# A change to a kernel

A Trainium2 kernel in raw Bass. Each change is traced through the code before it is run; then its result is given, and at the end why.

## The inputs

From the reference program:

~~~python
D_MODEL = 1024
BATCH = 1
SEQ = 256
DEPTH = 2
RET_HEADS = 4
RET_DK = 64
RET_DV = 64
RET_CHUNK = 128
ROPE_BASE = 10000.0
RWKV_HEADS = 6
RWKV_HEAD = 64
RWKV_W = RWKV_HEADS * RWKV_HEAD
DECAY_LORA = 64
AAA_LORA = 64
GATE_LORA = 128
RWKV_GN_EPS = 64e-5
GLA_HEADS = 4
GLA_DK = 48
GLA_DV = 96
GLA_GATE_LORA = 16
GLA_GATE_NORMALIZER = 16.0
GLA_CHUNK = 64
D_MIX = RET_HEADS * RET_DV + RWKV_W + GLA_HEADS * GLA_DV
PEER_HEADS = 8
PEER_NKEYS = 128
PEER_NEXPERTS = PEER_NKEYS * PEER_NKEYS
PEER_QDIM = 256
PEER_QHALF = PEER_QDIM // 2
PEER_TOPK = 16
PEER_BLOCK = 128
NORM_EPS = 1e-6
HEAD_NORM_EPS = 1e-5
RET_SIZES = (RET_HEADS * RET_DK, RET_HEADS * RET_DK, RET_HEADS * RET_DV, RET_HEADS * RET_DV)
RWKV_SIZES = (RWKV_W, RWKV_W, RWKV_W, DECAY_LORA, AAA_LORA, GATE_LORA)
GLA_SIZES = (GLA_HEADS * GLA_DK, GLA_HEADS * GLA_DK, GLA_HEADS * GLA_DV, GLA_GATE_LORA, GLA_HEADS * GLA_DV)
GROUP_SIZES = (sum(RET_SIZES), sum(RWKV_SIZES), sum(GLA_SIZES))
def setup_inputs(seed: int = 0) -> dict:
    key = jax.random.key(seed)
    ks = iter(jax.random.split(key, 32))
    nrm = lambda shape, scale: jax.random.normal(next(ks), shape, jnp.float32) * scale
    L = DEPTH
    return {
        "x": nrm((BATCH, SEQ, D_MODEL), 1.0),
        "norm_mix": 1.0 + nrm((L, D_MODEL), 0.02),
        "norm_ffn": 1.0 + nrm((L, D_MODEL), 0.02),
        "norm_final": 1.0 + nrm((D_MODEL,), 0.02),
        "w_in": nrm((L, D_MODEL, D_IN), D_MODEL ** -0.5),
        "w_out": nrm((L, D_MIX, D_MODEL), D_MIX ** -0.5),
        "rwkv_mu": jax.random.uniform(next(ks), (L, sum(RWKV_SIZES)), jnp.float32),
        "rwkv_w_up": nrm((L, DECAY_LORA, RWKV_W), 0.5 * DECAY_LORA ** -0.5),
        "rwkv_w_bias": jax.random.uniform(next(ks), (L, RWKV_W), jnp.float32, -6.0, 1.0),
        "rwkv_a_up": nrm((L, AAA_LORA, RWKV_W), AAA_LORA ** -0.5),
        "rwkv_a_bias": nrm((L, RWKV_W), 0.5),
        "rwkv_g_up": nrm((L, GATE_LORA, RWKV_W), GATE_LORA ** -0.5),
        "rwkv_k_k": 0.85 + nrm((L, RWKV_W), 0.1),
        "rwkv_k_a": 1.0 + nrm((L, RWKV_W), 0.1),
        "rwkv_r_k": nrm((L, RWKV_HEADS, RWKV_HEAD), 0.1),
        "rwkv_ln_w": 1.0 + nrm((L, RWKV_W), 0.02),
        "rwkv_ln_b": nrm((L, RWKV_W), 0.02),
        "gla_gk_up": nrm((L, GLA_GATE_LORA, GLA_HEADS * GLA_DK), GLA_GATE_LORA ** -0.5),
        "gla_gk_bias": nrm((L, GLA_HEADS * GLA_DK), 0.5),
        "gla_norm_w": 1.0 + nrm((L, GLA_HEADS * GLA_DV), 0.02),
        "peer_w_q": nrm((L, D_MODEL, PEER_HEADS * PEER_QDIM), D_MODEL ** -0.5),
        "peer_sub_keys": nrm((L, PEER_HEADS, 2, PEER_NKEYS, PEER_QHALF), PEER_QHALF ** -0.5),
        "peer_u": nrm((L, PEER_NEXPERTS, D_MODEL), D_MODEL ** -0.5),
        "peer_v": nrm((L, PEER_NEXPERTS, D_MODEL), PEER_TOPK ** -0.5),
    }
def setup_inputs(seed=0):
    import zlib
    import numpy as np
    out = dict(_drawn_inputs(seed))
    spreads = {}
    factors = {'norm_final': 9.046,
     'rwkv_ln_w': 2.903,
     'rwkv_ln_b': 3.049,
     'gla_norm_w': 2.971,
     'norm_ffn': 3.118}
    for name, (base, spread) in spreads.items():
        noise = np.random.default_rng([zlib.crc32(name.encode()), seed]).standard_normal(out[name].shape)
        drawn = base * np.exp(spread * noise) if base else spread * noise
        out[name] = __import__('jax').numpy.asarray(drawn.astype(out[name].dtype))
    for name, factor in factors.items():
        out[name] = (out[name] * factor).astype(out[name].dtype)
    return out
~~~

## The kernel

This version passes the check below. Parts that the changes do not touch are left out, as marked.

~~~python
from contextlib import ExitStack
import numpy as np
import concourse.bass as bass
from concourse import mybir
F32 = mybir.dt.float32
F32R = mybir.dt.float32r
U32 = mybir.dt.uint32
F16 = mybir.dt.float16
I32 = mybir.dt.int32
ALU = mybir.AluOpType
ACT = mybir.ActivationFunctionType
AX = mybir.AxisListType
P = 128
S = 256
NT = S // P
D = 1024
DC = D // P
L = 2
NH = 6
# ... lines 20 to 23 left out
N_IN = 15
N_CH = 8
N_OUT = 4
OUT_CHUNKS = [0, 1, 5, 6, 7, 2, 3, 4]
N_EARLY = 5
PH, TOPK, NKEYS = 8, 16, 128
NEG = -3.0e38
N_BODY, EXP_BODY, FREE, QB = 32, 7, 9, 10
N_QUAD = S // 4
ONES = 5
LATE = 4 * QB
SCRATCH = 75
# ... lines 36 to 46 stand in the diff
NC = sum(CAND_ROWS)
ROW_AT = np.concatenate([[0], np.cumsum(CAND_ROWS)[:-1]])
C_MIX, C_FFN, C_MU, C_WB, C_AB, C_KK, C_KA, C_RK, C_GB = 0, 8, 16, 27, 30, 33, 36, 39, 42
N_COLS = 44
W_WA, W_G, W_GK = 0, 384, 768
N_SMALL = 1024
K_ID, K_IOTA = 0, 128
N_CONST = 256
# ... lines 55 to 64 left out
def trunk(nc, x_in, w_in, w_out, cols, small, rows, norm_final, w_q, keys, u_t, v_t, const, xconst, out):
    with ExitStack() as ctx:
# ... lines 67 to 69 left out
        def sem(name, per_layer=True):
            s = ctx.enter_context(nc.semaphore(name))
            if per_layer:
                layer_sems.append(s)
            return s
        X = sb("x_res", [P, NT, D])
        HT = sb("h_t", [P, DC, S])
        HTH = sb("h_t_hi", [P, DC, S], F32R)
        HTL = sb("h_t_lo", [P, DC, S], F32R)
        RING = sb("w_ring", [P, 2, 2048])
        EH = sb("expert_hi", [P, 4, 512], F32R)
        EL = sb("expert_lo", [P, 4, 512], F32R)
        AH = sb("act_hi", [P, 2, S], F32R)
        AL = sb("act_lo", [P, 2, S], F32R)
        KONST = sb("const_sb", [P, N_CONST])
        ROWC = sb("row_consts", [P, 2, TOPK])
        COLS = sb("cols_sb", [P, N_COLS])
# ... lines 87 to 90 left out
        HOTX = sb("hot_extra", [P, 1024])
        STAT = sb("stat", [P, 96])
        BIGW = 128 * S
        BIG = sb("big", [P, BIGW])
        PS = ctx.enter_context(nc.psum_tensor("ps", [P, 8, 512], F32))
        ident = KONST[:, K_ID:K_ID + 128]
        iota = KONST[:, K_IOTA:K_IOTA + 128]
        used = [0]
        def big(n):
            a = used[0]
            used[0] += n
            assert used[0] <= BIGW, used[0]
            return BIG[:, a:a + n]
        XC = big(N_XCONST)
        HN = big(NT * D).rearrange("p (t d) -> p t d", t=NT)
# ... lines 106 to 142 left out
        GACC = BIG[:, decays:decays + 1536].rearrange("p (t h n) -> p t h n", t=3, h=GH)
        RSQ = HOTX[:, 0:512].rearrange("p (t n) -> p t n", t=NT)
        GSQ = GX.rearrange("p s b n -> p (s b n)")[:, 0:768].rearrange("p (t n) -> p t n", t=NT)
        XB = TT.rearrange("p u n -> p (u n)")[:, 0:768].rearrange("p (k n) -> p k n", k=NT)
# ... lines 147 to 154 stand in the diff
        assert used[0] % S == 0
        STAGE1 = used[0] // S
        VAL = big(32 * 16).rearrange("p (u n) -> p u n", u=32)
        IDX = big(32 * 16).rearrange("p (u n) -> p u n", u=32)
# ... lines 159 to 161 left out
        ROWKEY = big(256).rearrange("p (u n) -> p u n", u=16)
        ht_flat = HT[:, :, :].rearrange("p c n -> p (c n)")
        TOPV, POS, PICK, GATE, I1F, I2F, PICKI, COLN = (ht_flat[:, 256 * i:256 * (i + 1)].rearrange("p (u n) -> p u n", u=16) for i in range(8))
        ACTS = BIG[:, :].rearrange("p (e t) -> p e t", t=S)
# ... lines 166 to 183 stand in the diff
        cum_ready, exp_ready = sem("cum_ready"), sem("exp_ready")
# ... lines 185 to 205 left out
        rwkv_affine = sem("rwkv_affine")
# ... lines 207 to 215 stand in the diff
        uring = [sem("u0_landed"), sem("u1_landed")]
        u_lo_pool = sem("u_lo_pool")
        u_hi, u_lo, u_done, u_act = sem("u_hi"), sem("u_lo"), sem("u_done"), sem("u_act")
        stage1_done, ones_ready, u_mul = sem("stage1_done"), sem("ones_ready"), sem("u_mul")
# ... lines 220 to 226 stand in the diff
            return w_lo, 4 * i + m + 1
# ... lines 228 to 240 stand in the diff
            if m in D_MANY:
                return u_lo, 2 * (FREE - 1) + 6 * (j - FREE) + D_MANY.index(m) + 1
            return u_lo_pool, 8 + 6 * (FREE - 1) + 2 * (j - FREE) + P_FEW.index(m) + 1
        block = ctx.enter_context(nc.Block())
        early = layer_sems[:layer_sems.index(sc_out) + 1]
        @block.sync
# ... lines 247 to 269 stand in the diff
                        sp.wait_ge(*u_lows_made(4 * i + 2, j - 1, few))
                        sp.wait_ge(*u_lows_made(4 * i + 3, j - 1, few))
                        sp.dma_start(RING[:, i, :], u_t[l, 2 * j + i]).then_inc(uring[i], 16)
                for i in range(2):
                    sp.wait_ge(u_lo_pool, 4 * i + 4)
                    sp.dma_start(RING[:, i, :], u_t[l, 2 + i]).then_inc(uring[i], 16)
# ... lines 276 to 279 left out
                sp.wait_ge(passed, 4)
                for s in early:
                    sp.sem_clear(s)
                for i in range(2):
                    sp.wait_ge(*u_lows_made(4 * i + 2, N_BODY - 1, False))
                    sp.wait_ge(*u_lows_made(4 * i + 3, N_BODY - 1, False))
                    sp.dma_start(RING[:, i, :], v_t[l, i]).then_inc(vring[i], 16)
                with sp.Fori(1, 32) as j:
# ... lines 288 to 296 stand in the diff
                        sp.sem_clear(s)
                sp.sem_inc(go, 1)
            sp.dma_start(FROW, norm_final.partition_broadcast(P)).then_inc(final_row, 16)
            for t in range(NT):
                sp.wait_ge(y_ready, t + 1)
                sp.dma_start(out[0, t * P:(t + 1) * P, :], YOUT[:, t, :]).then_inc(stored, 16)
            sp.wait_ge(stored, 16 * NT)
# ... lines 304 to 317 stand in the diff
                    w_lo_m = EL[:, m, :].rearrange("p (c n) -> p c n", c=4)
# ... lines 319 to 324 stand in the diff
                    mm.then_inc(w_done, 1)
            def split_rows(i, bank, half):
                for t in range(NT) if half is None else [half]:
                    o = PS[:, bank, t * 256:(t + 1) * 256]
                    for m in range(4):
                        pe.wait_ge(*lows_made(i, m))
                        w_hi_m = EH[:, m, :].rearrange("p (c n) -> p c n", c=2)
                        w_lo_m = EL[:, m, :].rearrange("p (c n) -> p c n", c=2)
                        for c in range(2):
                            d = 2 * m + c
                            h_hi, h_lo = HTH[:, d, t * P:(t + 1) * P], HTL[:, d, t * P:(t + 1) * P]
                            pe.matmul(o, h_hi, w_hi_m[:, c, :], start=d == 0, stop=False)
                            pe.matmul(o, h_hi, w_lo_m[:, c, :], start=False, stop=False)
                            mm = pe.matmul(o, h_lo, w_hi_m[:, c, :], start=False, stop=d == DC - 1)
                        if t == NT - 1:
                            mm.then_inc(w_done, 1)
# ... lines 341 to 362 stand in the diff
                for c in range(CT):
# ... lines 364 to 558 left out
            def out_product(i, t, f):
                n = N_IN + i // 2
                pe.wait_ge(ring_landed[n % 2], 16 * (n // 2))
                w = RING[:, n % 2, :].rearrange("p (c n) -> p c n", c=2)
                return pe.matmul(PS[:, 4 + 2 * t + f, :], OT[:, i, t * P:(t + 1) * P], w[:, i % 2, f * 512:(f + 1) * 512],
                                 start=i == 0, stop=i == DC - 1, skip_group_check=True)
            def out_group_used(g):
                pe.wait_ge(res_done, g + 1)
                pe.sem_inc(ring_free, 1)
            def project_out():
                pe.wait_ge(chunk_o_out, 2)
                for i in range(N_EARLY):
# ... lines 571 to 573 left out
                    if i in (1, 3):
                        mm.then_inc(res_done, 1)
                        out_group_used(i // 2)
# ... lines 577 to 616 stand in the diff
                            pe.wait_ge(sc_out, m + 1)
# ... lines 618 to 624 stand in the diff
                pe.wait_ge(sel_ready, 1)
                for i, src in enumerate((I1F, I2F, GATE)):
# ... lines 627 to 629 left out
            def u_half(m, j, few):
# ... lines 631 to 644 left out
                w_hi = EH[:, m % 4, :].rearrange("p (c n) -> p c n", c=4)
                w_lo = EL[:, m % 4, :].rearrange("p (c n) -> p c n", c=4)
# ... lines 647 to 666 left out
            def v_half(m, j, first):
                e, f = m // 2, m % 2
                pe.wait_ge(v_lo, 8 * j + m + 1)
                pe.wait_ge(a_lo, 4 * j + e + 1)
                for t in range(NT):
                    o = PS[:, 2 * t + f, :]
                    a_hi_t, a_lo_t = AH[:, e % 2, t * P:(t + 1) * P], AL[:, e % 2, t * P:(t + 1) * P]
                    start = first and e == 0
                    pe.matmul(o, a_hi_t, EH[:, m % 4, :], start=start, stop=False, skip_group_check=True)
# ... lines 676 to 685 stand in the diff
                group(4)
                kk_sums()
                group(5)
# ... lines 689 to 729 left out
                group(14)
                units()
# ... lines 732 to 738 stand in the diff
                pe.sem_inc(passed, 1)
                with pe.Fori(1, FREE) as j:
# ... lines 741 to 747 left out
                with pe.Fori(QB, N_BODY - 1) as j:
                    u_and_quads(j, (1, 4, 6))
# ... lines 750 to 761 stand in the diff
            def link(ins):
# ... lines 763 to 794 stand in the diff
                        act.wait_ge(zeros_ready, 1)
# ... lines 796 to 800 left out
                elif g == 7:
                    ins = act.copy(GQK[:, 2:4, :], ps)
                elif g < 12:
                    ins = act.copy(ZRET[:, :, (g - 8) * 256:(g - 7) * 256], ps)
# ... lines 805 to 815 stand in the diff
                if first and m < 4:
                    act.wait_ge(w_done, 4 * len(SPLIT) - 3 + m)
                else:
                    act.wait_ge(u_done, 8 * j + m - 3)
                act.copy(EH[:, m % 4, :], RING[:, m // 4, (m % 4) * 512:(m % 4 + 1) * 512]).then_inc(u_hi, 1)
# ... lines 821 to 876 left out
            def v_split(m, j, first):
# ... lines 878 to 881 left out
                else:
                    act.wait_ge(v_done, 8 * j + m - 3)
                act.copy(EH[:, m % 4, :], RING[:, m // 4, (m % 4) * 512:(m % 4 + 1) * 512]).then_inc(v_hi, 1)
            def a_split(e, j, first):
# ... lines 886 to 888 left out
                else:
                    if first and e == 2:
                        act.wait_ge(u_mul, 2 + 128 - LATE)
                    act.wait_ge(v_done, 8 * j + 2 * e - 2)
# ... lines 893 to 907 stand in the diff
                        act.activation(SIGA[:, c, 0, :], PS[:, 4 + c // 2, o], ACT.Sigmoid, bias=COLS[:, C_WB + c:C_WB + c + 1]).then_inc(sig_ready, 1)
                        act.activation(SIGA[:, c, 1, :], PS[:, 6 + c // 2, o], ACT.Sigmoid, bias=COLS[:, C_AB + c:C_AB + c + 1]).then_inc(sig_ready, 1)
# ... lines 910 to 1002 left out
                act.wait_ge(proj_out, N_IN)
# ... lines 1004 to 1006 left out
                act.activation(STAT[:, 80:96], STAT[:, 64:80], ACT.Sqrt).then_inc(hsd_ready, 1)
                for t in range(NT):
                    act.wait_ge(ot_done, t + 1)
                    act.copy(OT[:, 0:4, t * P:(t + 1) * P], PS[:, 2 * t, :].rearrange("p (c n) -> p c n", c=4))
                    act.copy(OT[:, 4, t * P:(t + 1) * P], PS[:, 2 * t + 1, 0:P]).then_inc(ot_out, 1)
                act.wait_ge(var_ready, 1)
                act.activation(STAT[:, 44:56], STAT[:, 32:44], ACT.Sqrt).then_inc(sd_ready, 1)
                for t in range(NT):
# ... lines 1015 to 1040 stand in the diff
                    u_body(j)
                    ones(bass.ds(LATE - ONES + ONES * j, ONES), ONES)
# ... lines 1043 to 1058 left out
                for i in range(3):
                    act.wait_ge(sel_done, i + 1)
                    src = PS[:, i, 0:S]
# ... lines 1062 to 1076 left out
                u_and_gates(N_BODY - 2, 2, False)
                u_and_gates(N_BODY - 1, 0, True)
                for m in range(4, 8):
# ... lines 1080 to 1085 stand in the diff
                            a_split(m // 2, j, False)
# ... lines 1087 to 1098 stand in the diff
            for t in range(NT):
                dve.wait_ge(x_landed[t], 16)
            steps = [0]
            def link(ins):
# ... lines 1103 to 1131 stand in the diff
                link(dve.tensor_tensor(TMP[:, 0:2, :], r[:, :, 0:256], r[:, :, 1:257], ALU.subtract))
                for b in range(2):
# ... lines 1134 to 1139 left out
                dve.sem_inc(mixed, 1)
            def col(n, c):
# ... lines 1142 to 1202 left out
            def rwkv_units():
# ... lines 1204 to 1228 left out
                for n, b in enumerate(LEVELS[1:]):
# ... lines 1230 to 1242 left out
                    for k in range(NT):
                        dve.wait_ge(z_done, 2 * n + k + 1)
                        u0 = k * NH
                        for i, dst in enumerate((TI, TT)):
                            z = PS[:, 4 + 2 * k + i, 0:384]
                            if b < 64:
                                half = dst[:, u0:u0 + NH, :].rearrange("p u (q a b) -> p (u q) a b", a=2, b=b)[:, :, i, :]
                                ins = dve.tensor_tensor(half, half, z.rearrange("p (m b) -> p m b", b=b), ALU.add)
                            elif i == 1:
                                half = dst[:, u0:u0 + NH, 64:128]
# ... lines 1253 to 1461 left out
            def u_and_gated(j, quads, next_quads, last):
# ... lines 1463 to 1490 left out
                u_muls(2, j, q + quads)
# ... lines 1492 to 1556 stand in the diff
                gates()
# ... lines 1558 to 1560 left out
                dve.sem_inc(u_mul, 2)
                dve.sem_inc(quad_out, 3)
                dve.wait_ge(sel_out, 4)
                dve.scalar_tensor_tensor(GATEL[:, :], PS[:, 2, 0:S], GATE_SCALE, GATET[:, :], ALU.mult, ALU.subtract).then_inc(sel_out, 1)
# ... lines 1565 to 1577 left out
                with dve.Fori(1, 32) as j:
                    for m in range(8):
# ... lines 1580 to 1597 stand in the diff
            def u_lows(m, j):
                pool.wait_ge(u_hi, 8 * j + m + 1)
                pool.tensor_tensor(EL[:, m % 4, :], RING[:, m // 4, (m % 4) * 512:(m % 4 + 1) * 512], EH[:, m % 4, :].bitcast(F32), ALU.subtract).then_inc(u_lo_pool, 1)
            steps = [0]
            def link(ins):
                steps[0] += 1
                ins.then_inc(pool_step, 1)
                pool.wait_ge(pool_step, steps[0])
# ... lines 1606 to 1629 left out
            with pool.Fori(0, L) as l:
# ... lines 1631 to 1661 left out
                pool.sem_inc(passed, 1)
# ... lines 1663 to 1669 left out
                with pool.Fori(QB, N_BODY) as j:
# ... lines 1671 to 1677 stand in the diff
    const[:, K_IOTA:K_IOTA + P] = np.arange(P)
# ... lines 1679 to 1701 left out
def lay_out(a):
# ... lines 1703 to 1717 left out
    w_in = chunked(np.concatenate([*rw, gkd, np.zeros((L, D, 112), f), head_pad(w[:, :, g0:g0 + 192]), head_pad(w[:, :, g0 + 192:g0 + 384]),
                                   w[:, :, 0:1024], w[:, :, g0 + 384:g0 + 768], w[:, :, g0 + 784:g0 + 1168]], -1))
    w_out = a["w_out"].reshape(L, DC, P, D)[:, OUT_CHUNKS].reshape(L, N_OUT, 2, P, D)
    w_out = np.ascontiguousarray(w_out.transpose(0, 1, 3, 2, 4)).reshape(L, N_OUT, P, 2 * D)
# ... lines 1722 to 1734 left out
    keys = np.ascontiguousarray(a["peer_sub_keys"].reshape(L, 16, P, P).transpose(0, 3, 1, 2)).reshape(L, P, 2048)
# ... lines 1736 to 1751 left out
~~~

## The check

Each version is built for the chip and then run in the instruction-level simulator with its race detector on. The run must end, and the outputs must be finite and agree with the reference within bounds. A version can fail by a data race, a semaphore race, a deadlock, NaN or inf, wrong values, a read of memory that it has not written, or a refusal by the build. The simulator fills memory that was never written with NaN and refuses most reads of bytes that still belong to an earlier tile. The race detector takes semaphore waits and drains, with what follows from them, as order. Queue order serves between TensorE's matmuls and transposes, except in the row-tile case below; on another engine it does not order a compute instruction's write after an earlier compute instruction's read, whatever the distance. It also counts as data races, when nothing orders them, two engines on one PSUM bank and 32-partition quadrant, reads included; two matmuls from different row tiles of one tiling mode into one bank and quadrant; and two Pool instructions in which different Q7 cores both read or both write the same 16 partitions, the cores being counted from each operand's start partition. A wait on an engine's compute instruction covers its earlier compute instructions. Most reads of SBUF or PSUM bytes last written under another tensor's name are refused, padding included.

## Change 1, to the kernel above

~~~diff
--- before.py
+++ after.py
@@ -36,11 +36,9 @@
 GATE_SCALE = 2.0 ** 15
 D_FEW, P_MANY = (2, 6), (0, 1, 3, 4, 5, 7)
 D_MANY, P_FEW = (0, 1, 2, 4, 5, 6), (3, 7)
-KEY_LOAD = N_IN + N_OUT
-N_RING = KEY_LOAD + 1 + PH
-IN_SPLIT, Q_SPLIT = range(1, N_IN), range(1, PH)
-SPLIT = [*IN_SPLIT, *(KEY_LOAD + 1 + g for g in Q_SPLIT)]
-WHOLE = [n for n in range(N_RING) if n not in SPLIT and n != KEY_LOAD]
+Q_LOAD = N_IN + N_OUT
+N_RING = Q_LOAD + PH
+SPLIT = [*range(N_IN), *range(Q_LOAD, N_RING)]
 LOG_DECAY_SCALE = -float(np.exp(-0.5))
 NORM_EPS, HEAD_EPS, GN_EPS = 1e-6, 1e-5, 64e-5
 CAND_ROWS = [TOPK // (i + 1) for i in range(TOPK)]
@@ -147,8 +145,7 @@
         OT = HT
         used[0] = 0
         QT = big(16 * S).rearrange("p (b n) -> p b n", b=16)
-        HNF = big(NT * D).rearrange("p (t d) -> p t d", t=NT)
-        KEYS = big(16 * P).rearrange("p (b n) -> p b n", b=16)
+        KEYS = BIG[:, 4096:6144]
         used[0] = SCRATCH * S
         SC = big(NT * 2048).rearrange("p (u n) -> p u n", u=32)
         SC2 = big(2048).rearrange("p (u n) -> p u n", u=16)
@@ -166,18 +163,20 @@
         HOT = [v.bitcast(F16).rearrange("p (m n) -> p m n", m=16) for v in (ht_flat[:, 0:1024], ht_flat[:, 1024:2048], HOTX[:, :])]
         GATEH = HOTX[:, 0:128].bitcast(F16)
         DECODE = PS[:, 0:4, :].rearrange("p b n -> p (b n)").rearrange("p (m u n) -> p m u n", m=8, u=16)
+        DIAG = HOTX[:, 768:1024].rearrange("p (t n) -> p t n", t=NT)
+        SQUARES = [HN, BIG[:, 0:NT * D].rearrange("p (t d) -> p t d", t=NT)]
         FROW = BIG[:, 0:D]
         YOUT = BIG[:, D:D + NT * D].rearrange("p (t d) -> p t d", t=NT)
         const_landed = sem("const_landed", False)
         rows_made = sem("rows_made", False)
         x_landed = [sem("x0_landed", False), sem("x1_landed", False)]
         go = sem("layer_go", False)
-        first_landed = sem("first_landed", False)
+        first_landed, second_landed = sem("first_landed", False), sem("second_landed", False)
         params_landed, ring0_landed, ring1_landed = sem("params_landed"), sem("ring0_landed"), sem("ring1_landed")
-        ring_free, keys_copied = sem("ring_free"), sem("keys_copied")
+        ring_free, keys_landed = sem("ring_free"), sem("keys_landed")
         sumsq_ready, rms_ready, rstd_ready, rstd_turned = sem("sumsq_ready"), sem("rms_ready"), sem("rstd_ready"), sem("rstd_turned")
-        h_ready, h_turned, ht_ready = sem("h_ready"), sem("h_turned"), sem("ht_ready")
-        proj_done, proj_out = sem("proj_done"), sem("proj_out")
+        diag_ready, h_turned, h_hi, h_lo = sem("diag_ready"), sem("h_turned"), sem("h_hi"), sem("h_lo")
+        proj_out = sem("proj_out")
         mixed = sem("mixed")
         zeros_ready = sem("zeros_ready")
         tanh_ready, lora_done, sig_ready = sem("tanh_ready"), sem("lora_done"), sem("sig_ready")
@@ -207,9 +206,8 @@
         mix_ready, rwkv_ready = sem("mix_ready"), sem("rwkv_ready")
         ot_done, ot_out = sem("ot_done"), sem("ot_out")
         res_done, res_out = sem("res_done"), sem("res_out")
-        split_ready = sem("split_ready")
         w_hi, w_lo, w_done = sem("w_hi"), sem("w_lo"), sem("w_done")
-        q_done, q_out, sc_done, sc_out = sem("q_done"), sem("q_out"), sem("sc_done"), sem("sc_out")
+        q_out, sc_done, sc_out = sem("q_out"), sem("sc_done"), sem("sc_out")
         passed, arrived = sem("passed"), sem("layer_arrived")
         dve_step, act_step, pool_step = sem("dve_step"), sem("act_step"), sem("pool_step")
         gdiff_ready, gexp_ready, sel_ready, sel_done, sel_out = sem("gdiff_ready"), sem("gexp_ready"), sem("sel_ready"), sem("sel_done"), sem("sel_out")
@@ -220,7 +218,7 @@
         hot_eq, hot_gate, quad_done, quad_out = (sem(n) for n in ("hot_eq", "hot_gate", "quad_done", "quad_out"))
         vring = [sem("v0_landed"), sem("v1_landed")]
         v_hi, v_lo, a_hi, a_lo, v_done = sem("v_hi"), sem("v_lo"), sem("a_hi"), sem("a_lo"), sem("v_done")
-        peer_out = sem("peer_out")
+        v_top, peer_out = sem("v_top"), sem("peer_out")
         final_row, y_ready, stored = sem("final_row", False), sem("y_ready", False), sem("stored", False)
         ring_landed = [ring0_landed, ring1_landed]
         def lows_made(i, m):
@@ -228,13 +226,9 @@
         def freed(n):
             if n in SPLIT:
                 return lows_made(SPLIT.index(n), 3)
-            if n == KEY_LOAD:
-                return keys_copied, 1
-            return ring_free, WHOLE.index(n) + 1
-        def in_group_done(g):
-            return (w_done, 4 * SPLIT.index(g) + 4) if g in IN_SPLIT else (proj_done, WHOLE.index(g) + 1)
-        def q_group_done(g):
-            return (w_done, 4 * SPLIT.index(KEY_LOAD + 1 + g) + 4) if g in Q_SPLIT else (q_done, 1)
+            return ring_free, n - N_IN + 1
+        def group_done(n):
+            return w_done, 4 * SPLIT.index(n) + 4
         def u_lows_made(m, j, few):
             if few:
                 return (u_lo, 2 * (j - 1) + D_FEW.index(m) + 1) if m in D_FEW else (u_lo_pool, 8 + 6 * (j - 1) + P_MANY.index(m) + 1)
@@ -247,23 +241,30 @@
         def _(sp):
             def first_loads(l):
                 sp.dma_start(COLS[:, :], cols[l]).then_inc(first_landed, 16)
-                for i in range(2):
-                    sp.dma_start(RING[:, i, :], w_in[l, i]).then_inc(first_landed, 16)
+                sp.dma_start(RING[:, 0, :], w_in[l, 0]).then_inc(first_landed, 16)
+            def second_load(l):
+                sp.dma_start(RING[:, 1, :], w_in[l, 1]).then_inc(second_landed, 16)
             for t in range(NT):
                 sp.dma_start(X[:, t, :], x_in[0, t * P:(t + 1) * P, :]).then_inc(x_landed[t], 16)
             sp.dma_start(KONST[:, :], const).then_inc(const_landed, 16)
             first_loads(0)
+            second_load(0)
+            sp.sem_inc(go, 1)
             with sp.Fori(0, L) as l:
                 sp.dma_start(XC, xconst).then_inc(params_landed, 16)
                 sp.dma_start(SM, small[l]).then_inc(params_landed, 16)
                 sp.dma_start(ROWS, rows[l].partition_broadcast(P)).then_inc(params_landed, 16)
-                src = ([w_in[l, g] for g in range(N_IN)] + [w_out[l, g] for g in range(N_OUT)] + [keys[l]]
+                src = ([w_in[l, g] for g in range(N_IN)] + [w_out[l, g] for g in range(N_OUT)]
                        + [w_q[l, g] for g in range(PH)])
                 for n in range(2, N_RING):
+                    if n == Q_LOAD:
+                        sp.wait_ge(ot_done, 2 * NT)
+                        sp.dma_start(KEYS, keys[l]).then_inc(keys_landed, 16)
                     sp.wait_ge(*freed(n - 2))
                     sp.dma_start(RING[:, n % 2, :], src[n]).then_inc(ring_landed[n % 2], 16)
-                for i in range(2):
-                    sp.wait_ge(*freed(N_RING - 2 + i))
+                for n in (N_RING - 2, N_RING - 1):
+                    i = n % 2
+                    sp.wait_ge(*freed(n))
                     sp.dma_start(RING[:, i, :], u_t[l, i]).then_inc(uring[i], 16)
                 def next_u(j, few):
                     for i in range(2):
@@ -288,9 +289,10 @@
                     for i in range(2):
                         sp.wait_ge(v_lo, 8 * j + 4 * i - 4)
                         sp.dma_start(RING[:, i, :], v_t[l, 2 * j + i]).then_inc(vring[i], 16)
-                for i in range(2):
-                    sp.wait_ge(v_lo, 252 + 4 * i)
+                sp.wait_ge(v_lo, 252)
                 first_loads(L - 1)
+                sp.wait_ge(v_lo, 256)
+                second_load(L - 1)
                 sp.wait_ge(arrived, 4)
                 for s in layer_sems:
                     if s not in early:
@@ -304,14 +306,15 @@
         @block.tensor
         def _(pe):
             pe.wait_ge(const_landed, 16)
-            def turn_h(src, k):
-                for t in range(NT):
-                    pe.wait_ge(h_ready, NT * k + t + 1)
+            def turn_h(k):
+                for t in range(NT):
+                    pe.wait_ge(diag_ready, NT * k + t + 1)
                     for c in range(DC):
-                        mm = pe.transpose(PS[:, 2 * t + c // 4, (c % 4) * P:(c % 4 + 1) * P], src[:, t, c * P:(c + 1) * P], ident)
-                        if c % 4 == 3:
+                        mm = pe.matmul(PS[:, 4 - 4 * k + c // 2, c % 2 * S + t * P:c % 2 * S + (t + 1) * P], X[:, t, c * P:(c + 1) * P], DIAG[:, t, :],
+                                       start=True, stop=True)
+                        if t == NT - 1 and c % 2 == 1:
                             mm.then_inc(h_turned, 1)
-            def split_products(i, bank):
+            def split_products(i, bank, k=None):
                 for m in range(4):
                     pe.wait_ge(*lows_made(i, m))
                     w_hi_m = EH[:, m, :].rearrange("p (c n) -> p c n", c=4)
@@ -319,6 +322,8 @@
                     o = PS[:, bank, m // 2 * 256:(m // 2 + 1) * 256]
                     for c in range(4):
                         d = 4 * (m % 2) + c
+                        if k is not None and m < 2:
+                            pe.wait_ge(h_lo, DC * k + d + 1)
                         pe.matmul(o, w_hi_m[:, c, :], HTH[:, d, :], start=d == 0, stop=False)
                         pe.matmul(o, w_hi_m[:, c, :], HTL[:, d, :], start=False, stop=False)
                         mm = pe.matmul(o, w_lo_m[:, c, :], HTH[:, d, :], start=False, stop=d == DC - 1)
@@ -341,22 +346,10 @@
             def group(g, half=None):
                 if g >= 4 and half != 1:
                     pe.wait_ge(proj_out, g - 3)
-                if g in IN_SPLIT:
-                    if g == IN_SPLIT[0]:
-                        pe.wait_ge(split_ready, 2)
-                    if g < N_CH:
-                        split_products(SPLIT.index(g), g % 4)
-                    else:
-                        split_rows(SPLIT.index(g), g % 4, half)
-                    return
-                pe.wait_ge(ht_ready, 4)
-                w = RING[:, g % 2, :].rearrange("p (b c n) -> p b c n", b=2, c=DC)
-                for b in range(2):
-                    for c in range(DC):
-                        mm = pe.matmul(PS[:, g % 4, b * 256:(b + 1) * 256], w[:, b, c, :], HT[:, c, :], start=c == 0, stop=c == DC - 1)
-                mm.then_inc(proj_done, 1)
-                pe.wait_ge(proj_done, 1)
-                pe.sem_inc(ring_free, 1)
+                if g < N_CH:
+                    split_products(g, g % 4, 0 if g == 0 else None)
+                else:
+                    split_rows(g, g % 4, half)
             def lora():
                 pe.wait_ge(params_landed, 48)
                 pe.wait_ge(tanh_ready, 1)
@@ -577,40 +570,22 @@
                 pe.wait_ge(rwkv_ready, 1)
                 turn_out(N_EARLY, DC)
                 pe.wait_ge(ot_out, 4)
-                for i in range(N_EARLY, DC):
-                    for t in range(NT):
-                        for f in range(2):
-                            mm = out_product(i, t, f)
-                        if i == DC - 1:
-                            mm.then_inc(res_done, 1)
-                    if i == 5:
-                        mm.then_inc(res_done, 1)
-                        out_group_used(2)
-                pe.wait_ge(res_done, 5)
-                pe.sem_inc(ring_free, 1)
+                for t in range(NT):
+                    for f in range(2):
+                        mm = out_product(5, t, f)
+                mm.then_inc(res_done, 1)
+                out_group_used(2)
+                for t in range(NT):
+                    for f in range(2):
+                        out_product(6, t, f)
+                        out_product(7, t, f).then_inc(res_done, 1)
+                out_group_used(6)
             def queries():
-                kn = N_IN + N_OUT
                 for g in range(PH):
-                    n = kn + 1 + g
-                    if g == 0:
-                        pe.wait_ge(ht_ready, 8)
-                        pe.wait_ge(res_out, 4)
                     if g >= 4:
                         pe.wait_ge(q_out, g - 3)
-                    if g in Q_SPLIT:
-                        if g == Q_SPLIT[0]:
-                            pe.wait_ge(split_ready, 4)
-                        split_products(SPLIT.index(n), g % 4)
-                        continue
-                    pe.wait_ge(ring_landed[n % 2], 16 * (n // 2))
-                    w = RING[:, n % 2, :].rearrange("p (b c n) -> p b c n", b=2, c=DC)
-                    for b in range(2):
-                        for c in range(DC):
-                            mm = pe.matmul(PS[:, g % 4, b * 256:(b + 1) * 256], w[:, b, c, :], HT[:, c, :],
-                                           start=c == 0, stop=c == DC - 1)
-                    mm.then_inc(q_done, 1)
-                    pe.wait_ge(q_done, 1)
-                    pe.sem_inc(ring_free, 1)
+                    split_products(N_IN + g, 4 + g % 4, 1 if g == 0 else None)
+                pe.wait_ge(keys_landed, 16)
                 for t in range(NT):
                     for m in range(4):
                         if t:
@@ -618,7 +593,7 @@
                         pe.wait_ge(q_out, 2 * m + 2 if t == 0 else PH)
                         for i in range(4):
                             b = 4 * m + i
-                            mm = pe.matmul(PS[:, 4 + m, i * P:(i + 1) * P], QT[:, b, t * P:(t + 1) * P], KEYS[:, b, :],
+                            mm = pe.matmul(PS[:, m, i * P:(i + 1) * P], QT[:, b, t * P:(t + 1) * P], KEYS[:, b * P:(b + 1) * P],
                                            start=True, stop=True)
                         mm.then_inc(sc_done, 1)
             def turn_sel():
@@ -676,10 +651,26 @@
                     pe.matmul(o, a_hi_t, EL[:, m % 4, :], start=False, stop=False, skip_group_check=True)
                     mm = pe.matmul(o, a_lo_t, EH[:, m % 4, :], start=False, stop=True, skip_group_check=True)
                 mm.then_inc(v_done, 1)
+            def v_ending():
+                for t in range(NT):
+                    for m in range(4, 8):
+                        e, f = m // 2, m % 2
+                        pe.wait_ge(v_lo, 248 + m + 1)
+                        pe.wait_ge(a_lo, 4 * (N_BODY - 1) + e + 1)
+                        o = PS[:, 2 * t + f, :]
+                        a_hi_t, a_lo_t = AH[:, e % 2, t * P:(t + 1) * P], AL[:, e % 2, t * P:(t + 1) * P]
+                        pe.matmul(o, a_hi_t, EH[:, m % 4, :], start=False, stop=False, skip_group_check=True)
+                        pe.matmul(o, a_hi_t, EL[:, m % 4, :], start=False, stop=False, skip_group_check=True)
+                        mm = pe.matmul(o, a_lo_t, EH[:, m % 4, :], start=False, stop=True, skip_group_check=True)
+                        if t == NT - 1:
+                            mm.then_inc(v_done, 1)
+                        elif m >= 6:
+                            mm.then_inc(v_top, 1)
             with pe.Fori(0, L) as l:
-                turn_h(HN, 0)
-                pe.wait_ge(first_landed, 48 * l + 48)
-                for g in range(3):
+                turn_h(0)
+                group(0)
+                pe.wait_ge(go, l + 1)
+                for g in range(1, 3):
                     group(g)
                 lora()
                 group(3)
@@ -732,7 +723,7 @@
                 invert()
                 chunks()
                 project_out()
-                turn_h(HNF, 1)
+                turn_h(1)
                 queries()
                 for m in range(8):
                     u_half(m, None, True)
@@ -750,12 +741,14 @@
                 u_and_quads(N_BODY - 1, (1,))
                 for m in range(8):
                     v_half(m, 0, True)
-                with pe.Fori(1, 32) as j:
+                with pe.Fori(1, N_BODY - 1) as j:
                     for m in range(8):
                         v_half(m, j, False)
+                for m in range(4):
+                    v_half(m, N_BODY - 1, False)
+                v_ending()
                 pe.wait_ge(v_done, 256)
                 pe.sem_inc(arrived, 1)
-                pe.wait_ge(go, l + 1)
         @block.scalar
         def _(act):
             steps = [0]
@@ -763,32 +756,39 @@
                 steps[0] += 1
                 ins.then_inc(act_step, 1)
                 act.wait_ge(act_step, steps[0])
-            def sumsq_tile(k, dst, t):
-                act.activation(dst[:, t, :], X[:, t, :], ACT.Square, accum_out=STAT[:, 4 * k + t:4 * k + t + 1]).then_inc(sumsq_ready, 1)
-            def root(k):
-                act.wait_ge(rms_ready, k + 1)
-                act.activation(STAT[:, 4 * k + 2:4 * k + 4], STAT[:, 4 * k:4 * k + 2], ACT.Sqrt).then_inc(rstd_ready, 1)
-            def evac_h(col, k):
+            def squares(k, t, f):
+                a = 8 * k + 2 * t + f
+                act.activation(SQUARES[k][:, t, f * 512:(f + 1) * 512], X[:, t, f * 512:(f + 1) * 512], ACT.Square, accum_out=STAT[:, a:a + 1]).then_inc(sumsq_ready, 1)
+            def root(k, t):
+                a = 8 * k + 4 + t
+                act.wait_ge(rms_ready, NT * k + t + 1)
+                act.activation(STAT[:, a:a + 1], STAT[:, a:a + 1], ACT.Sqrt, scale=1.0 / D).then_inc(rstd_ready, 1)
+            def root_table():
+                act.activation(STAT[:, 62:63], KONST[:, 0:1], ACT.Sqrt)
+            def h_split(col, k):
                 for c in range(DC):
-                    if c % 4 == 0:
-                        act.wait_ge(h_turned, 4 * k + c // 4 + 1)
-                    ins = act.activation(HT[:, c, 0:P], PS[:, c // 4, (c % 4) * P:(c % 4 + 1) * P], ACT.Identity, scale=COLS[:, col + c:col + c + 1])
-                    if c % 4 == 3:
-                        ins.then_inc(ht_ready, 1)
-            def w_split(i):
+                    if c % 2 == 0:
+                        act.wait_ge(h_turned, 4 * k + c // 2 + 1)
+                    act.activation(HTH[:, c, :], PS[:, 4 - 4 * k + c // 2, c % 2 * S:(c % 2 + 1) * S], ACT.Identity, scale=COLS[:, col + c:col + c + 1]).then_inc(h_hi, 1)
+            def landed(i):
                 n = SPLIT[i]
                 if n == 1:
-                    act.wait_ge(first_landed, 48 * l + 48)
+                    act.wait_ge(second_landed, 16 * l + 16)
                 else:
                     act.wait_ge(ring_landed[n % 2], 16 * (n // 2))
+            def w_high(i, m):
+                act.wait_ge(w_done, 4 * i - 3 + m)
+                act.copy(EH[:, m, :], RING[:, SPLIT[i] % 2, m * 512:(m + 1) * 512]).then_inc(w_hi, 1)
+            def w_split(i):
+                landed(i)
                 for m in range(4):
-                    if i:
-                        act.wait_ge(w_done, 4 * i - 3 + m)
-                    act.copy(EH[:, m, :], RING[:, n % 2, m * 512:(m + 1) * 512]).then_inc(w_hi, 1)
+                    w_high(i, m)
+            def first_split(m):
+                act.copy(EH[:, m, :], RING[:, 0, m * 512:(m + 1) * 512]).then_inc(w_hi, 1)
             def w_split_in(g):
-                w_split(SPLIT.index(g))
+                w_split(g)
             def evac_group(g):
-                act.wait_ge(*in_group_done(g))
+                act.wait_ge(*group_done(g))
                 ps = PS[:, g % 4, :].rearrange("p (b n) -> p b n", b=2)
                 if g < 6:
                     if g == 0:
@@ -805,11 +805,6 @@
                 else:
                     ins = act.copy(ZGLA[:, :, (g - 12) * 256:(g - 11) * 256], ps)
                 ins.then_inc(proj_out, 1)
-            def keys_out():
-                n = N_IN + N_OUT
-                act.wait_ge(ring_landed[n % 2], 16 * (n // 2))
-                link(act.copy(KEYS, RING[:, n % 2, :].rearrange("p (b n) -> p b n", b=16)))
-                act.sem_inc(keys_copied, 1)
             def u_split(m, j, first):
                 if m % 4 == 0:
                     act.wait_ge(uring[m // 4], 16 * (j + 1))
@@ -893,15 +888,18 @@
                 act.copy(AH[:, e % 2, :], ACTS[:, 4 * j + e, :]).then_inc(a_hi, 1)
             for t in range(NT):
                 act.wait_ge(x_landed[t], 16)
-                sumsq_tile(0, HN, t)
-            root(0)
+                for f in range(2):
+                    squares(0, t, f)
+                root(0, t)
+            act.wait_ge(first_landed, 32)
+            for m in range(4):
+                first_split(m)
             with act.Fori(0, L) as l:
                 steps[0] = 0
-                act.wait_ge(first_landed, 48 * l + 48)
-                evac_h(C_MIX, 0)
-                w_split(0)
-                act.wait_ge(ht_ready, 4)
-                act.copy(HTH[:, :, :], HT[:, :, :]).then_inc(split_ready, 1)
+                act.wait_ge(first_landed, 32 * l + 32)
+                h_split(C_MIX, 0)
+                w_split_in(1)
+                act.wait_ge(go, l + 1)
                 def gates_of_decay():
                     for c in range(CT):
                         o = slice(c % 2 * 256, c % 2 * 256 + 256)
@@ -1015,26 +1013,28 @@
                     act.wait_ge(ot_done, NT + t + 1)
                     act.copy(OT[:, N_EARLY:DC, t * P:(t + 1) * P], PS[:, 2 * t, 0:384].rearrange("p (c n) -> p c n", c=3)).then_inc(ot_out, 1)
                 for t in range(NT):
-                    act.wait_ge(res_out, 2 * t + 2)
-                    sumsq_tile(1, HNF, t)
-                root(1)
-                keys_out()
-                evac_h(C_FFN, 1)
-                act.wait_ge(ht_ready, 8)
-                act.copy(HTH[:, :, :], HT[:, :, :]).then_inc(split_ready, 1)
-                w_split(len(IN_SPLIT))
+                    for f in range(2):
+                        act.wait_ge(res_out, 2 * t + f + 1)
+                        squares(1, t, f)
+                    root(1, t)
+                    if t == 0:
+                        landed(N_IN)
+                    for m in range(2 * t, 2 * t + 2):
+                        w_high(N_IN, m)
+                h_split(C_FFN, 1)
+                w_split(N_IN + 1)
                 for g in range(PH):
-                    act.wait_ge(*q_group_done(g))
-                    act.copy(QT[:, 2 * g:2 * g + 2, :], PS[:, g % 4, :].rearrange("p (b n) -> p b n", b=2)).then_inc(q_out, 1)
+                    act.wait_ge(*group_done(Q_LOAD + g))
+                    act.copy(QT[:, 2 * g:2 * g + 2, :], PS[:, 4 + g % 4, :].rearrange("p (b n) -> p b n", b=2)).then_inc(q_out, 1)
                     if g + 2 < PH:
-                        w_split(len(IN_SPLIT) + g + 1)
+                        w_split(N_IN + g + 2)
                 for t in range(NT):
                     if t == NT - 1:
                         for m in range(4):
                             u_split(m, 0, True)
                     for m in range(4):
                         act.wait_ge(sc_done, 4 * t + m + 1)
-                        act.copy(SC[:, 16 * t + 4 * m:16 * t + 4 * m + 4, :], PS[:, 4 + m, :].rearrange("p (b n) -> p b n", b=4)).then_inc(sc_out, 1)
+                        act.copy(SC[:, 16 * t + 4 * m:16 * t + 4 * m + 4, :], PS[:, m, :].rearrange("p (b n) -> p b n", b=4)).then_inc(sc_out, 1)
                 u_body(0)
                 act.sem_inc(passed, 1)
                 with act.Fori(1, EXP_BODY) as j:
@@ -1080,6 +1080,7 @@
                     if m % 2 == 0:
                         a_split(m // 2, 0, True)
                     v_split(m, 0, True)
+                root_table()
                 with act.Fori(1, 32) as j:
                     for m in range(8):
                         if m % 2 == 0:
@@ -1087,12 +1088,16 @@
                         v_split(m, j, False)
                 act.wait_ge(v_hi, 256)
                 for t in range(NT):
-                    act.wait_ge(peer_out, 3 + t)
-                    if t == NT - 1:
-                        act.sem_inc(arrived, 1)
-                    sumsq_tile(0, HN, t)
-                root(0)
-                act.wait_ge(go, l + 1)
+                    for f in range(2):
+                        act.wait_ge(peer_out, 2 * t + f + 1)
+                        squares(0, t, f)
+                    root(0, t)
+                    if t == 0:
+                        act.wait_ge(first_landed, 64)
+                    for m in range(2 * t, 2 * t + 2):
+                        act.wait_ge(v_done, 256 - 3 + m)
+                        first_split(m)
+                act.sem_inc(arrived, 1)
         @block.vector
         def _(dve):
             dve.wait_ge(const_landed, 16)
@@ -1103,29 +1108,26 @@
                 steps[0] += 1
                 ins.then_inc(dve_step, 1)
                 dve.wait_ge(dve_step, steps[0])
-            def norm_rows(k, dst):
-                dve.wait_ge(sumsq_ready, NT * (k + 1))
-                a = 4 * k
-                dve.tensor_scalar(STAT[:, a:a + 2], STAT[:, a:a + 2], 1.0 / D, NORM_EPS, ALU.mult, ALU.add).then_inc(rms_ready, 1)
-                dve.wait_ge(rstd_ready, k + 1)
-                dve.reciprocal(STAT[:, a:a + 2], STAT[:, a + 2:a + 4]).then_inc(rstd_turned, 1)
-                dve.wait_ge(rstd_turned, k + 1)
-                for t in range(NT):
-                    dve.tensor_scalar(dst[:, t, :], X[:, t, :], STAT[:, a + t:a + t + 1], None, ALU.mult).then_inc(h_ready, 1)
-            def evac_h(col, k):
+            def scaled_diagonal(k, t):
+                a = 8 * k + 2 * t
+                m = 8 * k + 4 + t
+                dve.wait_ge(sumsq_ready, 4 * k + 2 * t + 2)
+                dve.tensor_scalar(STAT[:, m:m + 1], STAT[:, a:a + 1], STAT[:, a + 1:a + 2], NORM_EPS * D, ALU.add, ALU.add).then_inc(rms_ready, 1)
+                dve.wait_ge(rstd_ready, NT * k + t + 1)
+                dve.reciprocal(STAT[:, m + 2:m + 3], STAT[:, m:m + 1]).then_inc(rstd_turned, 1)
+                dve.wait_ge(rstd_turned, NT * k + t + 1)
+                dve.tensor_scalar(DIAG[:, t, :], ident, STAT[:, m + 2:m + 3], None, ALU.mult).then_inc(diag_ready, 1)
+            def h_lows(col, k):
                 for c in range(DC):
-                    if c % 4 == 0:
-                        dve.wait_ge(h_turned, 4 * k + 3 + c // 4)
-                    ins = dve.tensor_scalar(HT[:, c, P:S], PS[:, 2 + c // 4, (c % 4) * P:(c % 4 + 1) * P], COLS[:, col + c:col + c + 1], None, ALU.mult)
-                    if c % 4 == 3:
-                        ins.then_inc(ht_ready, 1)
-            def h_lows(n):
-                dve.wait_ge(split_ready, n)
-                dve.tensor_tensor(HTL[:, :, :], HT[:, :, :], HTH[:, :, :].bitcast(F32), ALU.subtract).then_inc(split_ready, 1)
+                    dve.wait_ge(h_hi, DC * k + 2 * (c // 2) + 2)
+                    dve.scalar_tensor_tensor(HTL[:, c, :], PS[:, 4 - 4 * k + c // 2, c % 2 * S:(c % 2 + 1) * S], COLS[:, col + c:col + c + 1],
+                                             HTH[:, c, :].bitcast(F32), ALU.mult, ALU.subtract).then_inc(h_lo, 1)
+            def w_low(i, m):
+                dve.wait_ge(w_hi, 4 * i + m + 1)
+                dve.tensor_tensor(EL[:, m, :], RING[:, SPLIT[i] % 2, m * 512:(m + 1) * 512], EH[:, m, :].bitcast(F32), ALU.subtract).then_inc(w_lo, 1)
             def w_lows(i):
                 for m in range(4):
-                    dve.wait_ge(w_hi, 4 * i + m + 1)
-                    dve.tensor_tensor(EL[:, m, :], RING[:, SPLIT[i] % 2, m * 512:(m + 1) * 512], EH[:, m, :].bitcast(F32), ALU.subtract).then_inc(w_lo, 1)
+                    w_low(i, m)
             def mix(g):
                 dve.wait_ge(proj_out, g + 1)
                 r = RAW[:, g % 2, :, :]
@@ -1492,65 +1494,71 @@
                 if last:
                     v_lows(3, 0)
                 u_muls(3, j, q + quads)
-            norm_rows(0, HN)
+            for t in range(NT):
+                scaled_diagonal(0, t)
+            w_lows(0)
             dve.wait_ge(rows_made, 2 * TOPK)
             with dve.Fori(0, L) as l:
                 steps[0] = 0
-                dve.wait_ge(first_landed, 48 * l + 48)
-                evac_h(C_MIX, 0)
-                h_lows(1)
+                dve.wait_ge(first_landed, 32 * l + 32)
+                h_lows(C_MIX, 0)
+                w_lows(1)
+                dve.wait_ge(go, l + 1)
                 for g in range(4):
-                    w_lows(g)
+                    if g:
+                        w_lows(g + 1)
                     mix(g)
                 scans()
-                w_lows(4)
+                w_lows(5)
                 mix(4)
                 kk_max()
                 keys_scaled()
-                w_lows(5)
+                w_lows(6)
                 kk_turned()
                 mix(5)
                 bonus()
-                w_lows(6)
+                w_lows(7)
                 gla_biases()
                 kk_units()
                 rows_of_a()
-                w_lows(7)
+                w_lows(8)
                 gla_gates()
                 columns_of_b()
-                w_lows(8)
+                w_lows(9)
                 dve.wait_ge(gacc_zero, 1)
                 level(0, 4)
-                w_lows(9)
+                w_lows(10)
                 rotate()
                 level(1, 4)
                 level(2, 4)
                 decayed(0, 6)
-                w_lows(10)
+                w_lows(11)
                 level(3, 6)
                 decayed(1, 4)
-                w_lows(11)
+                w_lows(12)
                 level(4, 6)
                 level(5, 4)
-                w_lows(12)
+                w_lows(13)
                 level(6, 4)
                 level(7, 6)
-                w_lows(13)
+                w_lows(14)
                 level(8, 4)
                 rwkv_units()
                 rwkv_chunks()
                 rwkv_out()
                 dve.sem_inc(rwkv_ready, 1)
                 for t in range(NT):
-                    dve.wait_ge(res_done, N_OUT + t)
                     for f in range(2):
+                        dve.wait_ge(res_done, 4 + 2 * t + f)
                         xs = X[:, t, f * 512:(f + 1) * 512]
                         dve.tensor_tensor(xs, xs, PS[:, 4 + 2 * t + f, :], ALU.add).then_inc(res_out, 1)
-                dve.wait_ge(res_out, 4)
-                norm_rows(1, HNF)
-                evac_h(C_FFN, 1)
-                h_lows(3)
-                for i in range(len(IN_SPLIT), len(SPLIT)):
+                        if t == 1:
+                            w_low(N_IN, f)
+                    scaled_diagonal(1, t)
+                for m in range(2, 4):
+                    w_low(N_IN, m)
+                h_lows(C_FFN, 1)
+                for i in range(N_IN + 1, len(SPLIT)):
                     w_lows(i)
                 topk()
                 dve.sem_inc(passed, 1)
@@ -1580,18 +1588,23 @@
                         if m % 2 == 0:
                             a_lows(m // 2, j)
                         v_lows(m, j)
-                for f in range(2):
-                    dve.wait_ge(v_done, 255 + f)
-                    for t in range(NT):
+                for t in range(NT):
+                    for f in range(2):
+                        if t == 0:
+                            dve.wait_ge(v_top, f + 1)
+                        else:
+                            dve.wait_ge(v_done, 256 - 1 + f)
                         xs = X[:, t, f * 512:(f + 1) * 512]
                         dve.tensor_tensor(xs, xs, PS[:, 2 * t + f, :], ALU.add).then_inc(peer_out, 1)
-                dve.wait_ge(peer_out, 4)
+                        if t == 1:
+                            w_low(0, f)
+                    scaled_diagonal(0, t)
+                for m in range(2, 4):
+                    w_low(0, m)
                 dve.sem_inc(arrived, 1)
-                norm_rows(0, HN)
-                dve.wait_ge(go, l + 1)
             dve.wait_ge(final_row, 16)
             for t in range(NT):
-                dve.scalar_tensor_tensor(YOUT[:, t, :], X[:, t, :], STAT[:, t:t + 1], FROW, ALU.mult, ALU.mult).then_inc(y_ready, 1)
+                dve.scalar_tensor_tensor(YOUT[:, t, :], X[:, t, :], STAT[:, 6 + t:7 + t], FROW, ALU.mult, ALU.mult).then_inc(y_ready, 1)
         @block.gpsimd
         def _(pool):
             pool.wait_ge(const_landed, 16)
@@ -1671,7 +1684,7 @@
                     for m in P_FEW:
                         u_lows(m, j)
                 pool.sem_inc(arrived, 1)
-                pool.wait_ge(go, l + 1)
+                pool.wait_ge(go, l + 2)
 def constants():
     const = np.zeros((P, N_CONST), np.float32)
     const[:, K_ID:K_ID + P] = np.eye(P)
~~~

### Trace

1. Hunks in order.
   - Constants: `KEY_LOAD` goes, `Q_LOAD` = 19, `N_RING` = 27, `SPLIT` = 0..14 and 19..26.
   - Buffers: `KEYS` becomes `BIG[:, 4096:6144]`; `DIAG` is `HOTX[:, 768:1024]`; `SQUARES` is `HN` or `BIG[:, 0:2048]`.
   - Semaphores: adds `second_landed`, `keys_landed`, `diag_ready`, `h_hi`, `h_lo`, `v_top`. `first_landed` and `second_landed` are global. `freed` and `group_done` are rewritten.
   - SP: `first_loads` carries `COLS` and ring 0, `second_load` ring 1; an initial `go` increment; keys by DMA; the u loads follow n = 25, 26; the end loads are split around `v_lo` 252 and 256.
   - PE: `turn_h` multiplies `X` by `DIAG`; every group is split; output products are reordered; queries use banks 4 to 7 and scores 0 to 3; `v_ending` is new; the `go` wait moves after `group(0)`.
   - ACT: half-row squares, a root per t, `h_split`, `w_high`, `first_split`, and a tail that splits the next layer's first weights.
   - DVE: `scaled_diagonal`, `h_lows`, `w_low`, reordered residual additions, `YOUT` scale from `STAT[:, 6 + t]`.
   - Pool waits for `go` at l + 2.

2. Ring counts. Slot 0 takes n = 2, 4, ..., 26 and slot 1 takes 3, 5, ..., 25, so load n brings its semaphore to 16 * (n // 2). For n = 17, `freed` gives `ring_free` 3, for n = 18 it gives 4. Increments come from `out_group_used(0)`, `(1)`, `(2)` and `(6)`, four in all. The first u loads use `i = n % 2`: n = 25 frees slot 1, which receives `u_t[l, 1]`; n = 26 frees slot 0, which receives `u_t[l, 0]`. The counts agree.

3. Output products. `res_done` is 2 after the early ones and 3 after i = 5, matching `out_group_used(2)`. The four (t, f) pairs bring it to 4, 5, 6, 7. DVE waits for `4 + 2 * t + f`, the value reached when bank 4 + 2t + f is complete. PE then writes another bank. `out_group_used(6)` waits for 7. Closed.

4. Could the keys DMA block the ring? It waits for `ot_done` 4, two increments from the early turn and two from `turn_out(N_EARLY, DC)`. Loads n = 17 and 18 are issued before that wait, and the turn needs neither n = 19 nor keys. The loop moves. Scores wait for `keys_landed` 16 before reading `KEYS`.

5. Normalization and banks. For k = 0, `turn_h` writes banks 4 to 7; for k = 1, banks 0 to 3. The last t of odd c increments `h_turned` once per bank, and ACT waits for `c // 2 + 1`. DVE's `h_lows` waits for `h_hi` 2 * (c // 2) + 2, so both ACT reads of the bank are complete: no ACT and DVE collision. The Trainium skill's PSUM page counts even two reads in one bank and quadrant as a collision, and this wait closes it. Group 0 waits for each `h_lo` up to 8 in m = 0 and 1, and later groups follow. Each product in `turn_h` is complete in one matmul, so clearing written-bits with start=True loses no sum. `X` times diag(r), scaled per column afterwards, gives the normalized transpose.

6. RMS: root of (sum + D * eps) / D through `scale=1.0 / D`, reciprocal in column `8k + 6 + t`. For k = 0 that is 6 and 7, which final `YOUT` reads. The values agree.

7. Tail of V. In `v_ending`, t = 0 does m = 4..7 and increments `v_top` at 6 and 7; DVE reads banks 0 and 1 after values 1 and 2. t = 1 brings `v_done` to 253..256; DVE reads banks 2 and 3 after 255 and 256. ACT overwrites `EH` slot m only after `v_done` 253 + m, the last reader of that slot. Closed.

8. Clears. `w_hi`, `w_lo`, `w_done`, `sumsq_ready`, `h_turned` and the like lie in `early`, cleared after `passed` 4 and before the v loads; tail increments follow those loads. Late semaphores are cleared after `arrived` 4, and PE, ACT and DVE touch only early or global ones before their `go` wait. `go` is 1 initially, 2 after l = 0, 3 after l = 1; Pool waits for 2, then 3. No stall.

9. First weights in the tail: who orders ring 0's DMA before ACT's copy? SP does `sp.wait_ge(v_lo, 252)` then `first_loads(L - 1)`, which writes `COLS` and `RING[:, 0, :]`, each adding 16 to `first_landed`. The semaphore is never cleared. Start: 32. Tail of l = 0: rises to 64. Tail of l = 1: rises to 96, since SP issues `first_loads(L - 1)` in every trip.
   ACT waits in the tail with `act.wait_ge(first_landed, 64)`, a constant without `l`. At l = 0 this is the full count and `first_split` reads landed data. At l = 1 the value has been 64 since the head of that layer, where `32 * l + 32` required it. The wait passes at once.

10. Is there another order at l = 1? `first_split(0)` also waits for `peer_out` 1 and 2, `rms_ready` and `v_done` 253. These follow from DVE and PE work on data already split; none follows from completion of SP's DMA. SP starts that DMA after `v_lo` 252, and nothing else waits for its completion. So the DMA's write of `RING[:, 0, :]` and `act.copy(EH[:, m, :], RING[:, 0, ...])` are unordered. DVE's `w_low(0, m)` reads the same bytes through `w_hi` only, and is equally unordered. The results of these reads in the last layer reach no output, so values would stay right, but the accesses remain concurrent.

11. `second_landed`: ACT waits `16 * l + 16` in `landed(1)`, at the head of each layer: 16 and 32, correct. The final second load has no reader.

12. Weighing: everything traced in the first layer holds. The second layer's tail reads ring 0 with a stale threshold of 64 against a needed 96, on every schedule. The values are harmless, so the forecast is a data race between the last `first_loads` DMA and the copies in `first_split`.

Verdict before the run: it fails with a data race (chance of passing: 7 in 100).

### Result

The version failed with a data race.

~~~text
RaceCondition: Single-core race (core 0)
READ(w_ring) without proper synchronization with prior op WRITE(w_ring) that updates first_landed to 96, but this READ only waited on first_landed >= 64. The prior op is SDMA packets on HWDGE queue of SP (qSPDynamicHW) engines 0,1,2,3,4,5,6,7,8,9,10,11,12,13,14,15 (#324 on engine 0).
Prior Instruction I-810 :  SP DMACopy out=[dt.float32@w_ring_set:[[4096, 128], [1, 2048]]] in=[dt.float32@w_in_set+3932160:[[2048, 128], [1, 2048]]] queue=qSPDynamicHW mode=Copy oob_is_err=True cce_op=AluOpType.bypass single_packet=False ant_dge_precooked=True  update:S[first_landed]+=16
Current Instruction I-4858 : ACT TensorCopy wait:S[v_done]>=253 out=[dt.float32r@expert_hi_set:[[2048, 128], [1, 512]]] in=[dt.float32@w_ring_set:[[4096, 128], [1, 512]]]  update:S[w_hi]++1
~~~

## Trying a fix

Steps 9 and 10 found this fault: the message pairs `first_landed` rising to 96 with ACT's `expert_hi` copy from `w_ring`, which waited only for 64. The repair must make the tail threshold follow the layer; `w_low(0, m)` then inherits the order through `w_hi`.

~~~diff
--- before.py
+++ after.py
@@ -1094,5 +1094,5 @@
                     root(0, t)
                     if t == 0:
-                        act.wait_ge(first_landed, 64)
+                        act.wait_ge(first_landed, 32 * l + 64)
                     for m in range(2 * t, 2 * t + 2):
                         act.wait_ge(v_done, 256 - 3 + m)
~~~

The threshold becomes 64 at l = 0 and 96 at l = 1, exactly the totals after each tail's two DMAs. SP issues them after `v_lo` 252 without needing this ACT wait, so no cycle arises. The head waits `32 * l + 32` keep their meaning. The remaining risk is a fault after the stopped instruction, in the last layer's tail or the final output; the printed waits there appear to close it. Chance of passing: 90 in 100.

The patched version passed the check.

The run confirms in the simulator that the one changed threshold cures the fault, and nothing behind it failed; the patched version was not run on a chip. It adds only the order that the reads need. In the last trip it gives up the overlap of ACT's copies with a load whose data no output uses. DVE's `w_low(0, m)` needs no edit, since it follows ACT through `w_hi`.

## Why change 1 failed

The deciding rule is on the Trainium skill's DMA page: only the full completion count orders a reader after the DMA. Before the change, the weights that `first_loads` puts into ring 0 were read only in the next trip, behind the head's wait for `48 * l + 48`, so the load of the last tail had no reader.

On a chip the copy could take stale or half-landed bytes, but in the last layer no matmul reads what these copies and `w_low` leave in `EH` and `EL`, so no output would change (not run). Only the checker objects.

The trace in hindsight. The forecast was right, and steps 9 and 10 decided it. Step 4 takes the four `ot_done` increments from `turn_out`, whose body is left out, though ACT's waits `t + 1` and `NT + t + 1` bear them out. The patched version, which differs by one wait, met no fault in the simulator in the banks, ring counts, clears and `go` of steps 2 to 8. It also orders the DVE read that step 10 names.

To carry over. When a read of prefetched data moves from the head of a loop into its tail, and its DMA semaphore is never cleared, recompute the threshold for every trip, the last included, even if the last trip's data is never used.
